# A change to a kernel

A Trainium2 kernel in Tile. Each change is traced through the code before it is run; then its result is given, and at the end why.

## The inputs

From the reference program:

~~~python
D_MODEL = 1024
BATCH = 1
SEQ = 128
DEPTH = 2
DEC_BATCH = 1
DEC_SEQ = 256
PAST_LEN = 128
GRID_W = 64
MIX_WIDTH = D_MODEL
A_WIDTH = MIX_WIDTH // 2
A_HEADS = 4
A_V_DIM = A_WIDTH // A_HEADS
A_QK_DIM = A_V_DIM // 2
B_WIDTH = MIX_WIDTH // 4
C_WIDTH = MIX_WIDTH - A_WIDTH - B_WIDTH
C_GROUPS = 4
C_GROUP_DIM = C_WIDTH // C_GROUPS
CHUNK = 128
CONV_W = 3
D_FF = 4 * D_MODEL
Q_BLOCK = 128
ROPE_BASE = 10000.0
ROPE_AXIS_DIM = A_QK_DIM // 2
IN_WIDTH = 3 * A_WIDTH + 3 * B_WIDTH + 2 * C_WIDTH
EPS = 1e-6
kernel_name = 'hybrid_diffattn_conv_chunkmlp_prefix_dit'
_drawn_inputs = setup_inputs
def setup_inputs(seed: int = 0) -> dict:
    key = jax.random.key(seed)
    ks = jax.random.split(key, 24)
    n = lambda k, s, sc: jax.random.normal(k, s, jnp.float32) * sc
    return {
        'x_prompt': n(ks[0], (BATCH, SEQ, D_MODEL), 1.0),
        'x_sample': n(ks[1], (DEC_BATCH, DEC_SEQ, D_MODEL), 1.0),
        'cache_k': n(ks[2], (DEC_BATCH, DEPTH, PAST_LEN, A_HEADS, 2 * A_QK_DIM), 1.0),
        'cache_v': n(ks[3], (DEC_BATCH, DEPTH, PAST_LEN, A_HEADS, A_V_DIM), 1.0),
        'c': n(ks[4], (DEC_BATCH, D_MODEL), 1.0),
        'c_ctx': n(ks[5], (D_MODEL,), 1.0),
        'w_mod': n(ks[6], (DEPTH, D_MODEL, 6 * D_MODEL), 0.5 * D_MODEL ** -0.5),
        'b_mod': n(ks[7], (DEPTH, 6 * D_MODEL), 0.02),
        'norm_mix': 1.0 + n(ks[8], (DEPTH, D_MODEL), 0.02),
        'norm_mlp': 1.0 + n(ks[9], (DEPTH, D_MODEL), 0.02),
        'w_in': n(ks[10], (DEPTH, D_MODEL, IN_WIDTH), D_MODEL ** -0.5),
        'lam_q1': n(ks[11], (DEPTH, A_QK_DIM), 0.1),
        'lam_k1': n(ks[12], (DEPTH, A_QK_DIM), 0.1),
        'lam_q2': n(ks[13], (DEPTH, A_QK_DIM), 0.1),
        'lam_k2': n(ks[14], (DEPTH, A_QK_DIM), 0.1),
        'subln': 1.0 + n(ks[15], (DEPTH, A_V_DIM), 0.02),
        'conv_w': n(ks[16], (DEPTH, CONV_W, B_WIDTH), CONV_W ** -0.5),
        'conv_b': n(ks[17], (DEPTH, B_WIDTH), 0.02),
        'w_s': n(ks[18], (DEPTH, C_GROUPS, CHUNK, CHUNK), CHUNK ** -0.5),
        'b_s': 1.0 + n(ks[19], (DEPTH, C_GROUPS, CHUNK), 0.02),
        'w_out': n(ks[20], (DEPTH, MIX_WIDTH, D_MODEL), MIX_WIDTH ** -0.5),
        'w_up': n(ks[21], (DEPTH, D_MODEL, D_FF), D_MODEL ** -0.5),
        'w_down': n(ks[22], (DEPTH, D_FF, D_MODEL), D_FF ** -0.5),
        'norm_final': 1.0 + n(ks[23], (D_MODEL,), 0.02),
    }
def setup_inputs(seed=0):
    import zlib
    import numpy as np
    out = dict(_drawn_inputs(seed))
    spreads = {}
    factors = {'norm_mix': 2.843,
     'norm_mlp': 4.576,
     'lam_q1': 6.32,
     'lam_k1': 6.1,
     'lam_q2': 7.442,
     'lam_k2': 8.0,
     'subln': 64.0,
     'conv_b': 24.869,
     'b_s': 25.344,
     'norm_final': 8.447,
     'cache_k': 8.0,
     'cache_v': 8.0}
    for name, (base, spread) in spreads.items():
        noise = np.random.default_rng([zlib.crc32(name.encode()), seed]).standard_normal(out[name].shape)
        drawn = base * np.exp(spread * noise) if base else spread * noise
        out[name] = __import__('jax').numpy.asarray(drawn.astype(out[name].dtype))
    for name, factor in factors.items():
        out[name] = (out[name] * factor).astype(out[name].dtype)
    return out
~~~

## The kernel

This version passes the check below.

~~~python
import heapq
import math
from contextlib import ExitStack
import concourse.bass as bass
import concourse.tile as tile
from concourse import mybir
from concourse._compat import with_exitstack
F32 = mybir.dt.float32
F32R = mybir.dt.float32r
AF = mybir.ActivationFunctionType
ALU = mybir.AluOpType
AX = mybir.AxisListType
P = 128
DM = 1024
KT = DM // P
DEPTH = 2
TP = 128
TS = 256
T = TP + TS
NH = 4
GRID_W = 64
EPS = 1e-6
FT = 4 * DM // P
HALF = FT // 2
NPRE = (3, 2)
PARTS = 4
WAIT = {
    "sums_up": (8, 7),
    "sums_down": (5, 0),
    "hid0": (1, 1),
    "hid1": (3, 3),
    "later": (4, 4),
    "later2": (4, 6),
    "spread": (2, 0),
    "final": (4, 3, 3, 3),
    "rstd": (3, 9),
    "at0": (1, 1),
    "at1": (2, 1),
    "at2": (3, 3),
    "at3": (2, 2),
    "at4": (5, 5),
    "at5": (1, 3),
    "at6": (4, 2),
    "at7": (2, 2),
    "at8": (2, 2),
    "at9": (2, 2),
    "at10": (3, 4),
    "at11": (1, 1),
    "at12": (1, 1),
    "k0": (1, 1),
    "k1": (5, 5),
    "k2": (1, 3),
    "q0": (1, 1),
    "q1": (5, 6),
    "q2": (1, 2),
    "fh0": (14, 14),
    "fh1": (2, 5),
    "fh2": (2, 2),
    "fh3": (5, 5),
    "cv0": (1, 3),
    "cv1": (2, 2),
    "cv2": (2, 3),
    "cm0": (1, 1),
    "sy": (2, 2),
    "normed": (3, 3),
    "wait_normed": (1, 12),
    "mix": (4, 4),
    "heads": (4, 1),
    "mods": (5, 0),
    "mods0": (2, 0),
    "sums": (7, 0),
    "sums0": (58, 0),
    "unit0": (24, 24),
    "head": (24, 24),
    "late": (0, 5),
    "unit": (8, 8),
}
GROUPS = ((0, 0, TP), (1, TP, T))
S_BMOD, S_NMIX, S_NMLP, S_SUBLN, S_CW, S_CB = 0, 48, 56, 64, 65, 71
S_LAYER = 73
S_FINAL = DEPTH * S_LAYER
S_ALL = S_FINAL + KT
Q0, K0, V0, GB0, GC0, XI0, U0, VS0 = 0, 512, 1024, 1536, 1792, 2048, 2304, 2560
TE = T + 2
@with_exitstack
def dit_kernel(ctx, tc, xT, cT, wmod, wmodT, wall, ck, cv, ws, lam, bs_in, small, rope, ident_in, yT, kT_out, v_out):
    nc = tc.nc
    const = ctx.enter_context(tc.tile_pool(name="const", bufs=1))
    wpool = ctx.enter_context(tc.tile_pool(name="wpool", bufs=1))
    work = ctx.enter_context(tc.tile_pool(name="work", bufs=2))
    ps = ctx.enter_context(tc.tile_pool(name="ps", bufs=1, space=bass.MemoryType.PSUM))
    ET = mybir.EngineType
    ctx.enter_context(tc.manual_schedule(engines={ET.PE, ET.Activation, ET.DVE, ET.Pool}))
    mm = nc.tensor.matmul
    ahead = wpool.tile([P, 1024], F32, tag="raw", name="raw", bufs=6)
    nc.sync.dma_start(ahead, wmod[0, 0])
    c_sb = const.tile([P, KT, 2], F32, name="c_sb")
    nc.sync.dma_start(c_sb, cT)
    ident = const.tile([P, P], F32, name="ident")
    x = const.tile([P, KT, T], F32, name="x")
    sm = const.tile([P, S_ALL], F32, name="sm")
    bs = const.tile([P, DEPTH, 2, P], F32, name="bs")
    rp = const.tile([P, 2, TS], F32, name="rp")
    ones_d = const.tile([P, P], F32, name="ones_d")
    nc.vector.memset(ones_d, 1.0 / DM)
    sel = const.tile([P, 2], F32, name="sel")
    sh = const.tile([P, KT, 32], F32, name="sh")
    nc.vector.memset(sh, 0.0)
    nc.scalar.preload_act_table_set("natural_log_exp_and_others")
    sct = const.tile([P, KT, 32], F32, name="sct")
    nc.vector.memset(sct, 0.0)
    se = const.tile([P, KT, 2], F32, name="se")
    nc.scalar.activation(se, c_sb, AF.Exp, scale=-1.0)
    nc.vector.tensor_scalar_add(se, se, 1.0)
    nc.vector.reciprocal(se, se)
    nc.vector.tensor_mul(sct[:, :, 0:2], c_sb, se)
    queue = []
    clock = [0, 0]
    def start(gen, delay=0):
        clock[1] += 1
        heapq.heappush(queue, (clock[0] + delay, clock[1], gen))
    def step():
        _, _, gen = heapq.heappop(queue)
        wait = next(gen, None)
        if wait is not None:
            start(gen, wait)
    def go(gen):
        wait = next(gen, None)
        if wait is not None:
            start(gen, wait)
    def tick(n=1):
        for _ in range(n):
            clock[0] += 1
            while queue and queue[0][0] <= clock[0]:
                step()
    def drain():
        while queue:
            clock[0] = max(clock[0], queue[0][0])
            step()
    def once(f, *args):
        f(*args)
        yield from ()
    def steps(gen, n, every):
        for i in range(n):
            next(gen, None)
            if i < n - 1:
                yield every
    ready = []
    state = {"chunk": 0}
    def raw_chunk(src):
        r = wpool.tile([P, 1024], F32, tag="raw", name="raw", bufs=6)
        nc.sync.dma_start(r, src)
        return r
    def refill(r=None):
        i = state["chunk"]
        if i == wall.shape[0]:
            return
        state["chunk"] = i + 1
        if r is None:
            r = raw_chunk(wall[i])
        hi = wpool.tile([P, 1024], F32R, tag="whi", name="whi", bufs=4)
        lo = wpool.tile([P, 1024], F32R, tag="wlo", name="wlo", bufs=4)
        ready.append((hi, lo))
        nc.scalar.copy(hi, r)
        yield 2
        nc.vector.tensor_sub(lo, r, hi.bitcast(F32))
    def chunk():
        return ready.pop(0)
    def acc_tile(name="acc"):
        return ps.tile([P, 512], F32, tag="acc", name=name, bufs=4)
    def misc_tile(name="misc"):
        return ps.tile([P, 512], F32, tag="misc", name=name, bufs=3)
    def temp(name):
        return work.tile([P, T], F32, name=name, tag="tA", bufs=4)
    def mm3(out, w, a, wsl, asl, first, last):
        (wh, wl), (ah, al) = w, a
        mm(out, wh[wsl], ah[asl], start=first, stop=False)
        mm(out, wh[wsl], al[asl], start=False, stop=False)
        mm(out, wl[wsl], ah[asl], start=False, stop=last)
    modv = [const.tile([P, 6, KT, 2], F32, name=f"modv{d}") for d in range(DEPTH)]
    amix = [const.tile([P, KT, 2], F32, name=f"amix{d}") for d in range(DEPTH)]
    amlp = [const.tile([P, KT, 2], F32, name=f"amlp{d}") for d in range(DEPTH)]
    def mod_done(d, v, base, dts=slice(0, KT)):
        def column(o):
            c = sm[:, d * S_LAYER + o + dts.start : d * S_LAYER + o + dts.stop]
            return c.unsqueeze(2).to_broadcast([P, dts.stop - dts.start, 2])
        nc.vector.tensor_add(modv[d][:, v, dts], base[:, dts], column(S_BMOD + v * KT))
        if v in (1, 4):
            nc.vector.scalar_tensor_tensor(
                (amix if v == 1 else amlp)[d][:, dts],
                modv[d][:, v, dts],
                1.0,
                column(S_NMIX if v == 1 else S_NMLP),
                ALU.add,
                ALU.mult,
            )
    def mod_products():
        for i, (d, v) in enumerate(MOD_PE):
            pm = ps.tile([P, 256], F32, tag="mod", name="pm", bufs=1)
            tr = work.tile([P, KT, 32], F32, name="tr", tag="rtmp", bufs=1)
            n = per = PARTS if i == 0 else 1
            width = 256 // n
            for f in range(n):
                own = slice(f * width, f * width + width)
                for q in range(KT // per):
                    w = ahead if (i, f, q) == (0, 0, 0) else raw_chunk(wmod[i, f * KT // per + q])
                    for k in range(per):
                        kt = q * per + k
                        for j in range(4):
                            mm(
                                pm[32 * j : 32 * j + 32, own],
                                sct[:, kt, :],
                                w[:, (4 * k + j) * width : (4 * k + j + 1) * width],
                                start=(kt == 0),
                                stop=(kt == KT - 1),
                            )
                    yield
                dts = slice(f * KT // n, (f + 1) * KT // n)
                nc.vector.transpose(tr[:, dts].rearrange("p a b -> p (a b)"), pm[:, own])
                mod_done(d, v, tr[:, :, 0:2], dts)
                yield
    hh = const.tile([P, KT, TE], F32R, name="hh")
    hl = const.tile([P, KT, TE], F32R, name="hl")
    cb = const.tile([P, 2, DM], F32, name="cb")
    rows = const.tile([P, 256], F32R, name="rows")
    pick = const.tile([P, 4, 2], F32R, name="pick")
    def spread_silu():
        part = work.tile([P, 2, KT, 32], F32, name="part", tag="e")
        hr = work.tile([P, KT, 2], F32R, name="hr", bufs=1)
        nc.gpsimd.memset(part[:, 0], 0.0)
        nc.scalar.copy(hr, sct[:, :, 0:2])
        nc.vector.tensor_copy(part[:, 0, :, 0:2], hr.bitcast(F32))
        nc.vector.tensor_sub(part[:, 0, :, 2:4], sct[:, :, 0:2], hr.bitcast(F32))
        nc.vector.transpose(*(part[:, i].rearrange("p a b -> p (a b)") for i in (1, 0)))
        nc.scalar.copy(rows, part[:, 1].rearrange("p a b -> p (a b)"))
        ident4 = ident.rearrange("p (j g) -> p j g", j=4)
        nc.vector.tensor_add(pick, ident4[:, :, 0:2], ident4[:, :, 2:4])
        nc.vector.reduce_sum(sel, ident.rearrange("p (j g) -> p g j", j=4)[:, 0:2], axis=AX.X)
        yield
        for g in range(2):
            out = cb[:, g].rearrange("p (k j c) -> p j k c", k=KT, j=4)
            for j in (0, 2):
                pb = misc_tile("pb")
                for i in range(2):
                    mm(pb[:, 256 * i : 256 * i + 256], pick[:, j + i, g : g + 1].to_broadcast([P, P]), rows, start=True, stop=True)
                nc.scalar.copy(out[:, j : j + 2], pb.rearrange("p (j k c) -> p j k c", j=2, k=KT))
                yield
    def mod_sums():
        for i, (d, v) in enumerate(MOD_DVE):
            mr = work.tile([P, KT, 2], F32, name="mr", bufs=2)
            for dt in range(KT):
                w = raw_chunk(wmodT[i, dt])
                for g in range(2):
                    junk = work.tile([P, DM], mybir.dt.bfloat16, name="junk", bufs=1)
                    nc.vector.scalar_tensor_tensor(
                        junk, w, 1.0, cb[:, g], ALU.mult, ALU.mult, accum_out=mr[:, dt, g : g + 1]
                    )
                    if (dt, g) == (KT - 1, 1):
                        mod_done(d, v, mr)
                    yield
    products = mod_products()
    sums = mod_sums()
    stat = {}
    def stat_tile(dt, eng=nc.gpsimd):
        sq = temp("sq")
        nc.scalar.activation(sq, x[:, dt, :], AF.Square)
        if dt == 0:
            stat["sq0"] = sq
        elif dt == 1:
            stat["acc"] = work.tile([P, T], F32, name="sacc", bufs=1)
            nc.vector.scalar_tensor_tensor(stat["acc"], stat["sq0"], 8.0 * EPS, sq, ALU.add, ALU.add)
        else:
            eng.tensor_add(stat["acc"], stat["acc"], sq)
    def rsqrt_refined(y, a, ms):
        nc.vector.tensor_mul(a, y, y)
        nc.vector.scalar_tensor_tensor(a, a, -0.5, ms, ALU.mult, ALU.mult)
        nc.vector.scalar_tensor_tensor(y, a, 1.5, y, ALU.add, ALU.mult)
    def rstd_of_x():
        pm = misc_tile("pstat")
        mm(pm[:, 0:T], ones_d, stat["acc"], start=True, stop=True)
        y = stat["rstd"] = work.tile([P, T], F32, name="rstd", bufs=1)
        yield 2
        nc.scalar.activation(y, pm[:, 0:T], AF.Ln)
        nc.scalar.activation(y, y, AF.Exp, scale=-0.5)
        yield 2
        a = work.tile([P, T], F32, name="rtmp", tag="rtmp", bufs=1)
        rsqrt_refined(y, a, pm[:, 0:T])
    def normed(scale, shift, every):
        def times(dt):
            t = temp("t")
            for g, a, b in GROUPS:
                nc.vector.scalar_tensor_tensor(
                    t[:, a:b], x[:, dt, a:b], scale[:, dt, g : g + 1], stat["rstd"][:, a:b], ALU.mult, ALU.mult
                )
            return t
        t = times(0)
        for dt in range(KT):
            for g, a, b in GROUPS:
                nc.scalar.activation(hh[:, dt, a:b], t[:, a:b], AF.Identity, bias=shift[:, dt, g : g + 1])
            ahead = times(dt + 1) if dt + 1 < KT else None
            for g, a, b in GROUPS:
                nc.vector.scalar_tensor_tensor(
                    hl[:, dt, a:b], t[:, a:b], shift[:, dt, g : g + 1], hh[:, dt, a:b].bitcast(F32),
                    ALU.add, ALU.subtract,
                )
            t = ahead
            if dt + 1 < KT:
                yield every
    def scaled_high(dt, scale):
        for g, a, b in GROUPS:
            nc.scalar.activation(hh[:, dt, a:b], x[:, dt, a:b], AF.Identity, scale=scale[:, dt, g : g + 1])
    def scaled_low(dt, scale):
        for g, a, b in GROUPS:
            nc.vector.scalar_tensor_tensor(
                hl[:, dt, a:b], x[:, dt, a:b], scale[:, dt, g : g + 1], hh[:, dt, a:b].bitcast(F32),
                ALU.mult, ALU.subtract,
            )
    def shift_columns(shift):
        nc.scalar.copy(hh[:, :, T:TE], shift)
        nc.vector.tensor_sub(hl[:, :, T:TE], shift, hh[:, :, T:TE].bitcast(F32))
    def residual(dt, pacc, gate):
        for g, a, b in GROUPS:
            nc.vector.scalar_tensor_tensor(
                x[:, dt, a:b], pacc[:, a:b], gate[:, dt, g : g + 1], x[:, dt, a:b], ALU.mult, ALU.add
            )
    def final_scale(dt, cols=slice(0, T)):
        xs = x[:, dt, cols]
        nc.scalar.activation(xs, xs, AF.Identity, scale=sm[:, S_FINAL + dt : S_FINAL + dt + 1])
    def finish_x(dt, pacc, gate, scale, last=False):
        residual(dt, pacc, gate)
        if scale is not None:
            yield 1
            scaled_high(dt, scale)
            yield 1
            scaled_low(dt, scale)
            stat_tile(dt)
        elif last:
            yield 1
            stat_tile(dt)
            final_scale(dt)
    def proj_tiles(a, n=1, cols=T, name="acc", order=tuple(range(KT)), later=0, make=acc_tile):
        w = [chunk() for _ in range(n)]
        pt = [make(name) for _ in range(n)]
        for i0, kt in enumerate(order):
            for i in range(n):
                mm3(pt[i][:, 0:cols], w[i], a, (slice(None), slice(kt * P, kt * P + P)),
                    (slice(None), kt, slice(0, cols)), i0 == 0, i0 == KT - 1)
                tick()
        for _ in range(n):
            start(refill(), later) if later else go(refill())
        return pt if n > 1 else pt[0]
    def proj_tokens(a, width):
        n = 512 // width
        acc = [acc_tile("nat") for _ in range(-(-3 // n))]
        out = [acc[i // n][:, i % n * width : (i % n + 1) * width] for i in range(3)]
        per = 1024 // width
        for c in range(KT // per):
            wh, wl = chunk()
            for i in range(per):
                kt = c * per + i
                cols = slice(i * width, i * width + width)
                for tt in range(T // P):
                    ah = a[0][:, kt, tt * P : tt * P + P]
                    al = a[1][:, kt, tt * P : tt * P + P]
                    o = out[tt]
                    mm(o, ah, wh[:, cols], start=(kt == 0 and tt % n == 0), stop=False)
                    mm(o, ah, wl[:, cols], start=False, stop=False)
                    mm(o, al, wh[:, cols], start=False, stop=(kt == KT - 1 and (tt % n == n - 1 or tt == 2)))
                    if width == 512 or tt < 2:
                        tick(1 if tt < 2 else 2)
            go(refill())
        return out
    def shift_products(raws, bias, t0, t1):
        n = t1 - t0
        pb = misc_tile("psh")
        for r in range(2):
            for j in range(4):
                kt = 4 * r + j
                mm(pb[32 * j : 32 * j + 32, 0 : n * P], sh[:, kt, :], raws[:, t0:t1, kt * P : kt * P + P],
                   start=(r == 0), stop=(r == 1))
        yield 2
        sb = work.tile([P, 512], F32, name="shb", tag="e")
        nc.scalar.copy(sb[:, 0 : n * P], pb[:, 0 : n * P])
        yield 2
        po = misc_tile("psb")
        for i in range(n):
            mm(po[:, 2 * i : 2 * i + 2], sb[:, i * P : i * P + P], sel, start=True, stop=True)
        yield 2
        nc.vector.tensor_copy(bias[:, t0:t1], po[:, 0 : 2 * n].rearrange("p (i g) -> p i g", g=2))
    z = const.tile([P, T + 3], F32, name="z")
    nc.gpsimd.memset(z, 0.0)
    ZSEG = ((0, TP, 1), (TP, T, 2))
    KSEG = ((0, 0, TP, 0), (1, TP, T, 2 * TP))
    neg_lam = const.tile([P, DEPTH], F32, name="neg_lam")
    subg = const.tile([P, DEPTH], F32, name="subg")
    def lambdas(d):
        li = 0.8 - 0.6 * math.exp(-0.3 * d)
        lv = work.tile([P, 4, 64], F32, name="lv", tag="e")
        nc.sync.dma_start(lv, lam[d])
        yield 2
        pr = work.tile([P, 2, 64], F32, name="lpr", bufs=1)
        nc.vector.tensor_mul(pr, lv[:, 0::2, :], lv[:, 1::2, :])
        s2 = work.tile([P, 2], F32, name="ls", bufs=1)
        nc.vector.reduce_sum(s2, pr, axis=AX.X)
        nc.scalar.activation(s2, s2, AF.Exp)
        yield 1
        nc.vector.tensor_sub(neg_lam[:, d : d + 1], s2[:, 1:2], s2[:, 0:1])
        nc.vector.tensor_scalar_add(neg_lam[:, d : d + 1], neg_lam[:, d : d + 1], -li)
        s = d * S_LAYER + S_SUBLN
        nc.vector.tensor_scalar_mul(subg[:, d : d + 1], sm[:, s : s + 1], 1.0 - li)
    for d in range(DEPTH):
        lay = d * S_LAYER
        wt = {name: waits[d] for name, waits in WAIT.items() if len(waits) == DEPTH}
        a = (hh, hl)
        bias = work.tile([P, 2 * NPRE[d], 2], F32, name=f"bias{d}", bufs=1)
        def evict(i):
            h = i // 2
            if i % 2 == 0:
                for g, s0, s1, off in KSEG:
                    nc.vector.tensor_mul(k_t[:, h, off : off + s1 - s0], pre[i][:, s0:s1], stat["rstd"][:, s0:s1])
            else:
                nc.vector.scalar_tensor_tensor(
                    q_t[:, h], pre[i][:, 0:T], 0.125, stat["rstd"], ALU.mult, ALU.mult
                )
        def mixer_tiles():
            mix = wpool.tile([P, HALF * T], F32, tag="hidL", name="mix")
            return (
                mix[:, 0:1152].rearrange("p (h t) -> p h t", h=3),
                mix[:, 1152:2688].rearrange("p (h t) -> p h t", h=3),
                mix[:, 2688:4224].rearrange("p (n c) -> p n c", n=3),
                mix[:, 4224:4736],
                mix[:, 4736:5248].rearrange("p (g t) -> p g t", g=NH),
                mix[:, 5248:6016].rearrange("p (n c) -> p n c", n=3),
            )
        if d == 0:
            raws = wpool.tile([P, 2 * NPRE[d], 1024], F32, tag="hidH", name="raws")
            w2 = [refill(raws[:, i]) for i in range(2 * NPRE[d])]
            spread = spread_silu()
            def load_raw(i):
                nc.sync.dma_start(raws[:, i], wall[i])
            def split(i):
                next(w2[i])
                next(w2[i], None)
            def scaled(dt):
                scaled_high(dt, amix[d])
                scaled_low(dt, amix[d])
            def load_x(dt):
                nc.sync.dma_start(x[:, dt], xT[:, dt])
            next(products)
            nc.sync.dma_start(sm, small)
            next(products)
            load_raw(0)
            load_x(0)
            load_x(1)
            for i in range(1, 4):
                load_raw(i)
            nc.sync.dma_start(ident, ident_in)
            next(w2[0])
            next(products)
            next(w2[0], None)
            for dt in range(2):
                scaled(dt)
            for i in range(1, 4):
                split(i)
            pre = [acc_tile("pkq") for _ in range(4)]
            w4 = [chunk() for _ in range(4)]
            def pre_step(j, kt):
                mm3(pre[j][:, 0:T], w4[j], a, (slice(None), slice(kt * P, kt * P + P)),
                    (slice(None), kt, slice(0, T)), kt == 0, kt == KT - 1)
                tick()
            for f in range(PARTS - 1):
                for s in range(8):
                    pre_step(s // 2, 2 * f + s % 2)
                    if s in ((5, 6), (0, 2), (0, 1))[f]:
                        next(products)
                for dt in (2 * f + 2, 2 * f + 3):
                    load_x(dt)
                if f == PARTS - 2:
                    for i in (4, 5):
                        load_raw(i)
                next(products)
                for dt in (2 * f + 2, 2 * f + 3):
                    scaled(dt)
                for dt in (2 * f, 2 * f + 1):
                    stat_tile(dt, eng=nc.vector)
                if f == 0:
                    next(spread)
            for dt in (KT - 2, KT - 1):
                stat_tile(dt, eng=nc.vector)
            def shifted():
                yield from steps(products, KT + 1, 2)
                nc.vector.tensor_copy(sh[:, :, 0:2], modv[0][:, 0])
                yield wt["wait_normed"]
                yield from normed(amix[d], modv[d][:, 0], wt["normed"])
            start(shifted(), 1)
            start(steps(spread, 4, 3), wt["spread"])
            start(rstd_of_x(), wt["rstd"])
            q_t, k_t, v_t, cv_t, wsT, vsn = mixer_tiles()
            for k in (4, 5):
                start(w2[k], 4 * k - 14)
            for i in range(4):
                start(once(evict, i), 10 + i)
            for j in range(4):
                for kt in (KT - 2, KT - 1):
                    pre_step(j, kt)
            for _ in range(2):
                start(refill(), wt["later2"])
            for i in (4, 5):
                pre.append(proj_tiles(a, 1, T, "pkq", later=wt["later"], make=misc_tile if i == 4 else acc_tile))
                evict(i)
        else:
            q_t, k_t, v_t, cv_t, wsT, vsn = mixer_tiles()
            start(rstd_of_x(), wt["rstd"])
            pre = proj_tiles(a, 2, TE, "pkq")
            def evict_all(i):
                nc.vector.tensor_copy(bias[:, i], pre[i][:, T:TE])
                evict(i)
            for i in range(2):
                start(once(evict_all, i), 1 + i)
            def norm_part():
                yield wt["wait_normed"]
                yield from normed(amix[d], modv[d][:, 0], wt["normed"])
            start(norm_part())
            for i in (2, 3):
                pre.append(proj_tiles(a, 1, TE, "pkq", later=wt["later"]))
                evict_all(i)
        def split_y(i, yf):
            nc.scalar.copy(y[:, 0, i], yf)
            yield wt["sy"]
            nc.vector.tensor_sub(y[:, 1, i], yf, y[:, 0, i].bitcast(F32))
        LO, HI = slice(0, 64), slice(64, 128)
        parts = {}
        def rope_apply(t):
            rt = work.tile([P, 2, TS], F32, name="rt", tag="rope", bufs=1)
            s, t1 = rt[:, 0], rt[:, 1]
            nc.vector.stream_shuffle(s, t, [(i + 16) % 32 for i in range(32)])
            nc.gpsimd.tensor_mul(t1, t, rp[:, 0])
            nc.gpsimd.tensor_mul(s, s, rp[:, 1])
            nc.gpsimd.tensor_add(t, t1, s)
        def keys(h):
            k = k_t[:, h % 3]
            nc.sync.dma_start(k[:, TP : 2 * TP], ck[d, h])
            nc.sync.dma_start(kT_out[d, h], k[:, 0:TP])
            yield wt["k0"]
            rope_apply(k[:, 2 * TP :])
            yield wt["k1"]
            kh = work.tile([P, 2, T], F32R, name="kh")
            kl = work.tile([P, T], F32R, name="kl")
            parts[h] = [kh, kl]
            for c, own in enumerate((LO, HI)):
                nc.scalar.copy(kh[own, c], k[own, TP:])
            yield wt["k2"]
            for c, (own, other) in enumerate(((LO, HI), (HI, LO))):
                nc.scalar.copy(kh[other, c], k[own, TP:])
                nc.vector.tensor_sub(kl[own], k[own, TP:], kh[own, c].bitcast(F32))
        def queries(h):
            q = q_t[:, h % 3]
            yield wt["q0"]
            rope_apply(q[:, TP:T])
            yield wt["q1"]
            qs = work.tile([P, 2, TS], F32R, name="qs")
            parts[h].append(qs)
            for c, own in enumerate((LO, HI)):
                nc.scalar.copy(qs[own, c], q[own, TP:T])
            yield wt["q2"]
            for c, (own, other) in enumerate(((LO, HI), (HI, LO))):
                nc.vector.tensor_sub(qs[other, c], q[own, TP:T], qs[own, c].bitcast(F32))
        def first_heads():
            for h in range(NPRE[d]):
                if h != 1:
                    if d == 0:
                        yield from shift_products(raws, bias, 2 * h, 2 * h + 4 - h)
                    qb = bias[:, 2 * h + 1 : 2 * h + 4 - h : 2]
                    nc.vector.tensor_scalar_mul(qb, qb, 0.125)
                if h == 2:
                    yield wt["fh0"]
                for g, s0, s1, off in KSEG:
                    kk = k_t[:, h, off : off + s1 - s0]
                    nc.scalar.activation(kk, kk, AF.Identity, bias=bias[:, 2 * h, g : g + 1])
                go(keys(h))
                yield wt["fh1"]
                for g, s0, s1, off in KSEG:
                    qq = q_t[:, h, s0:s1]
                    nc.scalar.activation(qq, qq, AF.Identity, bias=bias[:, 2 * h + 1, g : g + 1])
                yield wt["fh2"]
                go(queries(h))
                yield wt["fh3"]
        def later_heads():
            for h in range(NPRE[d], NH):
                pk = proj_tiles(a, name="pk")
                for g, s0, s1, off in KSEG:
                    nc.scalar.copy(k_t[:, h % 3, off : off + s1 - s0], pk[:, s0:s1])
                go(keys(h))
                pq = proj_tiles(a, name="pq")
                nc.scalar.mul(q_t[:, h % 3], pq[:, 0:T], 0.125)
                go(queries(h))
        at_tiles = {}
        def attention(h, u):
            nk = TP if u == 0 else T
            kh, kl, qs = parts[h]
            sc = [misc_tile("sc") for c in range(2)]
            for c in range(2):
                r = slice(64 * c, 64 * c + 64)
                if u == 0:
                    mm(sc[c][:, 0:TP], q_t[r, h % 3, 0:TP], k_t[r, h % 3, 0:TP], start=True, stop=True)
                else:
                    cols = slice((u - 1) * P, u * P)
                    mm(sc[c][:, 0:T], qs[:, c, cols], kh[:, c], start=True, stop=False)
                    mm(sc[c][:, 0:T], qs[r, c, cols], kl[r], start=False, stop=True)
            yield wt["at0"]
            nm = work.tile([P, 2], F32, name="nm")
            for c in range(2):
                nc.vector.tensor_reduce(nm[:, c : c + 1], sc[c][:, 0:nk], AX.X, ALU.max, negate=True)
            yield wt["at1"]
            e = work.tile([P, 2, T], F32, name="e", tag="e")
            s = work.tile([P, 2], F32, name="s")
            for c in range(2):
                nc.scalar.activation(
                    e[:, c, 0:nk], sc[c][:, 0:nk], AF.Exp, bias=nm[:, c : c + 1], accum_out=s[:, c : c + 1]
                )
            yield wt["at2"]
            nc.vector.reciprocal(s, s)
            nc.vector.tensor_scalar_mul(s[:, 1:2], s[:, 1:2], neg_lam[:, d : d + 1])
            nc.scalar.mul(e[:, 1, 0:nk], e[:, 1, 0:nk], s[:, 1:2])
            yield wt["at3"]
            nc.vector.scalar_tensor_tensor(e[:, 0, 0:nk], e[:, 0, 0:nk], s[:, 0:1], e[:, 1, 0:nk], ALU.mult, ALU.add)
            yield wt["at4"]
            pt = misc_tile("pt")
            for j in range(nk // P):
                nc.tensor.transpose(pt[:, j * P : j * P + P], e[:, 0, j * P : j * P + P], ident)
            yield wt["at5"]
            if u == 0:
                at_tiles[h] = (
                    work.tile([P, P], F32, name="atp"),
                    work.tile([P, 3, TS], F32, name="ats"),
                )
            atp, ats = at_tiles[h]
            if u == 0:
                nc.scalar.copy(atp, pt[:, 0:P])
            else:
                nc.scalar.copy(ats[:, :, (u - 1) * P : u * P], pt[:, 0:T].rearrange("p (j q) -> p j q", j=3))
            if u < 2:
                return
            yield wt["at6"]
            cols = slice(h * P, h * P + P)
            po = acc_tile("po")
            tiles = [(0, ((atp, v_t[:, 0, cols]),))]
            for i in range(2):
                vals = (cv_t[:, cols], v_t[:, 1, cols], v_t[:, 2, cols])
                tiles.append((i + 1, tuple((ats[:, j, i * P : i * P + P], vv) for j, vv in enumerate(vals))))
            for i, pairs in tiles:
                for j, (at, vv) in enumerate(pairs):
                    mm(po[:, i * P : i * P + P], at, vv, start=(j == 0), stop=(j == len(pairs) - 1))
            yield wt["at7"]
            o = work.tile([P, 3, P], F32, name="o", bufs=1)
            ms = work.tile([P, 3], F32, name="ms", bufs=1)
            for i in range(3):
                nc.scalar.activation(o[:, i], po[:, i * P : i * P + P], AF.Square, accum_out=ms[:, i : i + 1])
            yield wt["at8"]
            nc.vector.tensor_scalar(ms, ms, 1.0 / P, EPS, ALU.mult, ALU.add)
            r = work.tile([P, 3], F32, name="r", bufs=1)
            nc.scalar.activation(r, ms, AF.Ln)
            nc.scalar.activation(r, r, AF.Exp, scale=-0.5)
            yield wt["at9"]
            ra = work.tile([P, 3], F32, name="ra", bufs=1)
            rsqrt_refined(r, ra, ms)
            nc.vector.tensor_mul(
                o, po[:, 0:T].rearrange("p (i c) -> p i c", i=3), r.unsqueeze(2).to_broadcast([P, 3, P])
            )
            yield wt["at10"]
            pt = acc_tile("pot")
            for i in range(3):
                nc.tensor.transpose(pt[:, i * P : i * P + P], o[:, i], ident)
            yield wt["at11"]
            g = subg[:, d : d + 1]
            nc.scalar.activation(y[:, 0, h], pt[:, 0:T], AF.Identity, scale=g)
            yield wt["at12"]
            nc.vector.scalar_tensor_tensor(
                y[:, 1, h], pt[:, 0:T], g, y[:, 0, h].bitcast(F32), ALU.mult, ALU.subtract
            )
        def conv_input(ct, gc, px, cz):
            for s0, s1, off in ZSEG:
                nc.vector.tensor_mul(z[:, s0 + off : s1 + off], px[:, s0:s1], gc[:, s0:s1])
            yield wt["cv0"]
            w = lambda i: sm[:, lay + S_CW + 2 * i + ct : lay + S_CW + 2 * i + ct + 1]
            b = sm[:, lay + S_CB + ct : lay + S_CB + ct + 1]
            nc.scalar.activation(cz, z[:, 0 : T + 1], AF.Identity, bias=b, scale=w(0))
            yield wt["cv1"]
            for i in (1, 2):
                nc.vector.scalar_tensor_tensor(cz, z[:, i : T + 1 + i], w(i), cz, ALU.mult, ALU.add)
        def conv_output(ct, pb, cz):
            yf = temp("yf")
            for s0, s1, off in ZSEG:
                nc.vector.tensor_mul(yf[:, s0:s1], pb[:, s0:s1], cz[:, s0 + off - 1 : s1 + off - 1])
            yield wt["cv2"]
            yield from split_y(NH + ct, yf)
        def conv(ct):
            pg = proj_tiles(a, name="pgc")
            gc = work.tile([P, T], F32, name="gc", tag="tB", bufs=2)
            nc.scalar.copy(gc, pg[:, 0:T])
            px = proj_tiles(a, name="pxi")
            cz = work.tile([P, T + 1], F32, name="cz", tag="tB", bufs=2)
            go(conv_input(ct, gc, px, cz))
            pb = proj_tiles(a, name="pgb")
            go(conv_output(ct, pb, cz))
        def chunk_mix(ct, mx):
            pm = misc_tile("pmix")
            for g2 in range(2):
                g = 2 * ct + g2
                for i in range(3):
                    mm(pm[64 * g2 : 64 * g2 + 64, i * P : i * P + P], vsn[:, i, 64 * g : 64 * g + 64], wsT[:, g, :],
                       start=True, stop=True)
            yield wt["cm0"]
            nc.vector.tensor_add(
                mx, pm[:, 0:T].rearrange("p (a b) -> p a b", a=3),
                bs[:, d, ct].unsqueeze(1).to_broadcast([P, 3, P]),
            )
        def chunk_mlp(ct):
            mx = work.tile([P, 3, P], F32, name="mx", tag="tB", bufs=2)
            start(chunk_mix(ct, mx), wt["mix"])
            pu = proj_tiles(a, name="pu")
            yf = temp("yf")
            nc.vector.tensor_mul(yf, pu[:, 0:T], mx.rearrange("p a b -> p (a b)"))
            start(split_y(NH + 2 + ct, yf), 1)
        if d == 0:
            nc.sync.dma_start(rp, rope)
        nc.sync.dma_start(cv_t, cv[d])
        nc.sync.dma_start(wsT, ws[d])
        start(first_heads(), wt["heads"])
        if d == 0:
            nc.sync.dma_start(bs, bs_in)
            for i in range(DEPTH):
                start(lambdas(i), 4 + 4 * i)
            start(steps(products, 3 * KT + 3, wt["mods"]), wt["mods0"])
            start(steps(sums, 2 * KT, wt["sums"]), wt["sums0"])
        def units(h):
            for u in range(3):
                go(attention(h, u))
                yield wt["unit"]
        for h in range(NH):
            start(units(h), wt["unit0"] + wt["head"] * h + (wt["late"] if h > 1 else 0))
        nat = proj_tokens(a, 512)
        for i, pt in enumerate(nat):
            nc.scalar.copy(v_t[:, i, :], pt)
        nc.sync.dma_start(v_out[d], v_t[:, 0, :])
        y = wpool.tile([P, 2, KT, T], F32R, tag="hidH", name="y")
        if d == 0:
            conv(0)
        later_heads()
        for ct in range(1 - d, 2):
            conv(ct)
        nat = proj_tokens(a, 256)
        for i, pt in enumerate(nat):
            nc.scalar.copy(vsn[:, i, :], pt)
        for ct in range(2):
            chunk_mlp(ct)
        shift_columns(modv[d][:, 3])
        ya = (y[:, 0], y[:, 1])
        for i0 in range(0, KT, 2):
            outs = proj_tiles(ya, 2, T, "po2", (4, 5, 6, 0, 1, 2, 7, 3))
            for i in range(2):
                go(finish_x(i0 + i, outs[i], modv[d][:, 2], amlp[d]))
        if d == 1:
            start(steps(sums, 2 * KT, wt["sums_up"]), 2)
        for f in range(2):
            if d == 0:
                start(steps(sums, 16, wt["sums_up"]), 2)
            ah = wpool.tile([P, HALF, T], F32R, tag="hidH", name="ah")
            al = wpool.tile([P, HALF, T], F32R, tag="hidL", name="al")
            def hidden(i, pt, wait=0):
                if wait:
                    yield wait
                r = temp("relu")
                ub = work.tile([P, 2], F32, name="ub")
                nc.vector.tensor_copy(ub, pt[:, T:TE])
                nc.vector.tensor_mul(r, pt[:, 0:T], stat["rstd"])
                yield wt["hid0"]
                for g, s0, s1 in GROUPS:
                    nc.scalar.activation(r[:, s0:s1], r[:, s0:s1], AF.Relu, bias=ub[:, g : g + 1])
                nc.scalar.activation(r, r, AF.Square)
                nc.scalar.copy(ah[:, i], r)
                yield wt["hid1"]
                nc.vector.tensor_sub(al[:, i], r, ah[:, i].bitcast(F32))
            if f == 0:
                pts = proj_tiles(a, 2, TE, "pup")
                go(rstd_of_x())
                for i, pt in enumerate(pts):
                    go(hidden(i, pt, 5 + 2 * i))
            for i in range(2 - 2 * f, HALF):
                go(hidden(i, proj_tiles(a, 1, TE, "pup")))
            last = f == 1 and d + 1 == DEPTH
            if f == 1 and not last:
                shift_columns(modv[d + 1][:, 0])
            if d == 0:
                start(steps(sums, 24, wt["sums_down"]), 2)
            def down(pt, w, c, cols):
                for k in range(8):
                    kt = c * 8 + k
                    mm3(pt[:, cols], w, (ah, al), (slice(None), slice(k * P, k * P + P)),
                        (slice(None), kt, cols), kt == 0, kt == HALF - 1)
                    tick()
            for dt in range(KT - 1 if last else KT):
                pt = acc_tile("pdn")
                for c in range(2):
                    down(pt, chunk(), c, slice(0, T))
                    go(refill())
                go(finish_x(dt, pt, modv[d][:, 5], amix[d + 1] if f == 1 and not last else None, last))
    gate = modv[DEPTH - 1][:, 5]
    y = work.tile([P, T], F32, name="rstd", bufs=1)
    newton = work.tile([P, T], F32, name="rtmp", tag="rtmp", bufs=1)
    def finish_part(dt, group, pt):
        g, a, b = group
        cols = slice(a, b)
        nc.vector.scalar_tensor_tensor(
            x[:, dt, cols], pt[:, cols], gate[:, dt, g : g + 1], x[:, dt, cols], ALU.mult, ALU.add
        )
        yield 1
        sq = temp("sq")
        nc.scalar.activation(sq[:, cols], x[:, dt, cols], AF.Square)
        yield wf[0]
        pm = misc_tile("pstat")
        mm(pm[:, cols], ones_d, stat["acc"][:, cols], start=True, stop=False)
        mm(pm[:, cols], ones_d, sq[:, cols], start=False, stop=True)
        yield wf[1]
        nc.scalar.activation(y[:, cols], pm[:, cols], AF.Ln)
        nc.scalar.activation(y[:, cols], y[:, cols], AF.Exp, scale=-0.5)
        final_scale(dt, cols)
        yield wf[2]
        rsqrt_refined(y[:, cols], newton[:, cols], pm[:, cols])
        for k in range(0, KT, 2):
            eng = nc.gpsimd if k == 4 else nc.vector
            xs = x[:, k : k + 2, cols]
            eng.tensor_mul(xs, xs, y[:, cols].unsqueeze(1).to_broadcast([P, 2, b - a]))
            nc.sync.dma_start(yT[k : k + 2, :, cols].rearrange("k p t -> p k t"), xs)
            yield wf[3]
    w = [chunk() for _ in range(2)]
    wf = WAIT["final"]
    for group in reversed(GROUPS):
        pt = acc_tile("pdn")
        for c in range(2):
            down(pt, w[c], c, slice(*group[1:]))
        go(finish_part(KT - 1, group, pt))
    drain()
MOD_PE = ((0, 1), (0, 0), (0, 2), (0, 3), (0, 4))
MOD_DVE = ((0, 5), (1, 1), (1, 0), (1, 2), (1, 3), (1, 4), (1, 5))
_OUTS = [((KT, P, T), "float32"), ((DEPTH, NH, P, TP), "float32"), ((DEPTH, TP, 512), "float32")]
def _tiles(w, cols):
    import numpy as np
    return np.ascontiguousarray(w[:, cols : cols + P].reshape(KT, P, P).transpose(1, 0, 2)).reshape(P, 1024)
def _pack(inp):
    import numpy as np
    A = {k: np.asarray(v) for k, v in inp.items()}
    xt = np.concatenate([A["x_prompt"][0], A["x_sample"][0]], 0).T
    out = {"xT": xt.reshape(KT, P, T).transpose(1, 0, 2)}
    out["cT"] = np.stack([A["c_ctx"], A["c"][0]], 1).reshape(KT, P, 2).transpose(1, 0, 2)
    wm = A["w_mod"].reshape(DEPTH, KT, P, 6, KT, 4, 32)
    mods = [wm[d, :, :, v].transpose(0, 1, 3, 2, 4).reshape(KT, P, 1024) for d, v in MOD_PE]
    d, v = MOD_PE[0]
    first = wm[d, :, :, v].reshape(KT // PARTS, PARTS, P, PARTS, KT // PARTS, 4, 32).transpose(3, 0, 2, 1, 5, 4, 6)
    mods[0] = first.reshape(KT, P, 1024)
    out["wmod"] = np.stack(mods)
    wm = A["w_mod"].reshape(DEPTH, DM, 6, KT, P)
    out["wmodT"] = np.stack([wm[d, :, v].transpose(1, 2, 0) for d, v in MOD_DVE])
    chunks = []
    for d in range(DEPTH):
        w = A["w_in"][d]
        kq = [_tiles(w, base + h * P) for h in range(NH) for base in (K0, Q0)]
        wv = w[:, V0 : V0 + 512].reshape(4, 2, P, 512).transpose(0, 2, 1, 3)
        convs = [[_tiles(w, base + ct * P) for base in (GC0, XI0, GB0)] for ct in range(2)]
        n = 2 * NPRE[d]
        chunks += kq[:n] + list(wv.reshape(4, P, 1024))
        if d == 0:
            chunks += convs[0] + kq[n:] + convs[1]
        else:
            chunks += kq[n:] + convs[0] + convs[1]
        wv = w[:, VS0 : VS0 + 256].reshape(2, 4, P, 256).transpose(0, 2, 1, 3)
        chunks += list(wv.reshape(2, P, 1024))
        for ct in range(2):
            chunks.append(_tiles(w, U0 + ct * P))
        for i in range(KT):
            chunks.append(_tiles(A["w_out"][d], i * P))
        for f in range(2):
            for i in range(HALF):
                chunks.append(_tiles(A["w_up"][d], (f * HALF + i) * P))
            for dt in range(KT):
                for c in range(2):
                    r0 = f * 2048 + c * 1024
                    chunks.append(_tiles(A["w_down"][d][r0 : r0 + 1024], dt * P))
    out["wall"] = np.stack(chunks)
    out["ck"] = A["cache_k"][0].transpose(0, 2, 3, 1)
    out["cv"] = A["cache_v"][0].reshape(DEPTH, P, 512)
    out["ws"] = A["w_s"].transpose(0, 3, 1, 2)
    small = np.zeros((P, S_ALL), np.float32)
    lam = np.stack([A[n] for n in ("lam_q1", "lam_k1", "lam_q2", "lam_k2")], 1)
    out["lam"] = np.broadcast_to(lam[:, None], (DEPTH, P, 4, 64))
    out["bs"] = np.repeat(A["b_s"].reshape(DEPTH, 2, 2, P), 64, 2).transpose(2, 0, 1, 3)
    col = lambda v: v.reshape(-1, P).T
    for d in range(DEPTH):
        o = d * S_LAYER
        small[:, o + S_BMOD : o + S_BMOD + 48] = col(A["b_mod"][d])
        small[:, o + S_NMIX : o + S_NMIX + 8] = col(A["norm_mix"][d])
        small[:, o + S_NMLP : o + S_NMLP + 8] = col(A["norm_mlp"][d])
        small[:, o + S_SUBLN] = A["subln"][d]
        small[:, o + S_CW : o + S_CW + 6] = col(A["conv_w"][d])
        small[:, o + S_CB : o + S_CB + 2] = col(A["conv_b"][d])
    small[:, S_FINAL:] = col(A["norm_final"])
    out["small"] = small
    inv = (10000.0 ** (-np.arange(0, 32, 2, dtype=np.float32) / np.float32(32))).astype(np.float32)
    tok = np.arange(TS)
    ang = np.stack([(tok // GRID_W).astype(np.float32)[None] * inv[:, None],
                    (tok % GRID_W).astype(np.float32)[None] * inv[:, None]])
    cos, sin = np.cos(ang), np.sin(ang)
    cs = np.stack([cos, cos], 1).reshape(64, TS)
    sn = np.stack([-sin, sin], 1).reshape(64, TS)
    out["rope"] = np.stack([np.tile(cs, (2, 1)), np.tile(sn, (2, 1))], 1).astype(np.float32)
    out["ident"] = np.eye(P, dtype=np.float32)
    return {k: np.ascontiguousarray(v) for k, v in out.items()}
def kernel(**inputs):
    import numpy as np
    import concourse.bacc as bacc
    from concourse.bass_utils import run_bass_kernel_spmd
    packed = _pack(inputs)
    nc = bacc.Bacc("TRN2", target_bir_lowering=False, num_devices=1)
    arrays, args = {}, []
    for name, a in packed.items():
        arrays[f"in_{name}_dram"] = a
        args.append(nc.dram_tensor(f"in_{name}_dram", a.shape, mybir.dt.from_np(a.dtype), kind="ExternalInput").ap())
    for i, (shape, dtype) in enumerate(_OUTS):
        args.append(nc.dram_tensor(f"out_{i}_dram", shape, mybir.dt.from_np(np.dtype(dtype)), kind="ExternalOutput").ap())
    with tile.TileContext(nc) as tc:
        dit_kernel(tc, *args)
    r = run_bass_kernel_spmd(nc, [arrays], core_ids=[0]).results[0]
    y = r["out_0_dram"].reshape(DM, T).T
    y_prompt = np.ascontiguousarray(y[:TP])[None]
    y_sample = np.ascontiguousarray(y[TP:])[None]
    new_k = np.ascontiguousarray(r["out_1_dram"].transpose(0, 3, 1, 2))[None]
    new_v = r["out_2_dram"].reshape(1, DEPTH, TP, NH, P)
    return y_prompt, y_sample, new_k, new_v
~~~

## The check

Each version is built for the chip and then run in the instruction-level simulator with its race detector on. The run must end, and the outputs must be finite and agree with the reference within bounds. A version can fail by a data race, a semaphore race, a deadlock, NaN or inf, wrong values, a read of memory that it has not written, or a refusal by the build. The simulator fills memory that was never written with NaN and refuses most reads of bytes that still belong to an earlier tile. Tile gives a tile its slot at its first write; tiles of one tag take their slots in the order in which the code first writes them, while other ready work may be reordered; a deadlock over slots is found when the kernel is built. The race detector takes semaphore waits and drains, with what follows from them, as order. Queue order serves between TensorE's matmuls and transposes, except in the row-tile case below; on another engine it does not order a compute instruction's write after an earlier compute instruction's read, whatever the distance. It also counts as data races, when nothing orders them, two engines on one PSUM bank and 32-partition quadrant, reads included; two matmuls from different row tiles of one tiling mode into one bank and quadrant; and two Pool instructions in which different Q7 cores both read or both write the same 16 partitions, the cores being counted from each operand's start partition. A wait on an engine's compute instruction covers its earlier compute instructions. Most reads of SBUF or PSUM bytes last written under another tensor's name are refused, padding included.

## Change 1, to the kernel above

~~~diff
--- before.py
+++ after.py
@@ -22,7 +22,7 @@
 EPS = 1e-6
 FT = 4 * DM // P
 HALF = FT // 2
-NPRE = (3, 2)
+NPRE = (3, 3)
 PARTS = 4
 WAIT = {
     "sums_up": (8, 7),
@@ -53,7 +53,7 @@
     "q0": (1, 1),
     "q1": (5, 6),
     "q2": (1, 2),
-    "fh0": (14, 14),
+    "fh0": (14, 24),
     "fh1": (2, 5),
     "fh2": (2, 2),
     "fh3": (5, 5),
@@ -63,7 +63,7 @@
     "cm0": (1, 1),
     "sy": (2, 2),
     "normed": (3, 3),
-    "wait_normed": (1, 12),
+    "wait_normed": (1, 28),
     "mix": (4, 4),
     "heads": (4, 1),
     "mods": (5, 0),
@@ -521,7 +521,7 @@
                 yield wt["wait_normed"]
                 yield from normed(amix[d], modv[d][:, 0], wt["normed"])
             start(norm_part())
-            for i in (2, 3):
+            for i in range(2, 2 * NPRE[d]):
                 pre.append(proj_tiles(a, 1, TE, "pkq", later=wt["later"]))
                 evict_all(i)
         def split_y(i, yf):
@@ -920,7 +920,7 @@
     import concourse.bacc as bacc
     from concourse.bass_utils import run_bass_kernel_spmd
     packed = _pack(inputs)
-    nc = bacc.Bacc("TRN2", target_bir_lowering=False, num_devices=1)
+    nc = bacc.Bacc("TRN2", target_bir_lowering=False, num_devices=1, dynamic_dma_scratch_size=4096)
     arrays, args = {}, []
     for name, a in packed.items():
         arrays[f"in_{name}_dram"] = a
~~~

### Trace

1. Diff, in order.
   - `NPRE` layer 1 goes 2→3: `bias1` becomes [P,6,2], `_pack` order changes, `later_heads` covers only head 3.
   - `fh0` layer 1 goes 14→24, a delay taken only at h == 2.
   - `wait_normed` layer 1 goes 12→28: when `hh`/`hl` are rewritten.
   - The pre loop runs i = 2..5 and uses `acc`, `whi`, `wlo`.
   - `dynamic_dma_scratch_size=4096` alters the descriptor reserve.

2. Chunk order. Layer 1 packs `kq[:6]`, four V chunks, `kq[6:]` (two), then six conv chunks. The code pops 2+4, then 4, then 2 (head 3), then 6. The orders agree and the total is unchanged.

3. Does `normed` overwrite `hh` before the pre products read it? Count ticks from `start(norm_part())`. It steps at 1 and first writes dt=0 at 29, then every 3: 32, 35, up to 50. The projections occupy 32 ticks. The one for i=5 emits kt=0 at clock 24 and kt=1 at 25, before 29 and 32. `proj_tokens` reads kt=0 at 32, kt=1 at 36 and kt=7 at 60, after 29, 32 and 50. The values are right.

4. Bias and storage. `evict_all` fills `bias[:, 0..5]`. At h=0, `qb` is columns 1 and 3; at h=2 it is `5:6:2`, column 5. `k_t` and `q_t` have three head places, so head 2 fits. Each pre `acc` tile is evicted at once. Deferred refills come 4 ticks later and leave two ready pairs at worst.

5. Scratch. Every DMA is issued by `nc.sync`, which is HWDGE; the Trainium skill's DMA page places the descriptor ring on the SWDGE path only. The bias growth is 16 bytes.

6. Tags `kh`, `kl`, `qs` have two slots. In which order are they first written now? Let C be the clock at `start(first_heads(), 1)` in layer 1. Head 0 keys start at C+1. With fh1=5, fh2=2, fh3=5, head 1 starts at C+13 and the h=2 pass at C+25. The `fh0` wait moves `keys(2)` to C+49. With k0=1 and k1=5, `nc.scalar.copy(kh[own, c], ...)` for head 2 comes at C+55.

7. Head 3: `proj_tokens(a, 512)` takes 8×4 = 32 ticks and `pk` takes 8, so `go(keys(3))` is at C+40 and its `kh` copy at C+46. The first-write order is therefore head 0, 1, 3, 2. Head 3 takes head 0's slot, whose last reader is `attention(0, 2)` at C+24+16 = C+40; that closes.

8. Head 2 at C+55 needs head 1's slot. `units(1)` starts at C+48, so its score matmuls are at C+48, C+56 and C+64. The last reader of head 1's `kh` is emitted at C+64, nine ticks after the copy that needs the slot. ACT is in manual order, so everything emitted later on ACT stands behind that copy.

9. Can PE still reach the C+64 matmuls? They need two of the three `misc` slots.
   - `attention(1, 1)` takes two for `sc` at C+56. They are freed by its `Exp` on ACT at 56+1+1 = C+58.
   - `attention(1, 0)` takes the third for `pt` at 48+1+1+3+2+5 = C+60. It is freed by the ACT copy at C+63.

   All three releases lie on ACT behind the C+55 copy. That copy waits for the C+64 matmuls, and those wait for a slot released by the C+58 `Exp`. This is a closed cycle.

10. Does the same count condemn the previous version? There, head 2 came from `later_heads` with `kh` at C+46. Head 3's `pk` ended at C+56, putting its `kh` at C+62, also ahead of C+64. But the `Exp` at C+58 was already emitted, so two `misc` slots were free and PE could reach the reader. That resolves the count: early by two ticks is harmless, early by nine spans the `Exp`.

11. Remaining places. `qs` for head 3 is written at C+55 and for head 2 at 49+7+1+6 = C+63, after C+58, so it adds no separate cycle. Head 2's units start at C+77, after all three entries of `parts[2]` exist. Layer 0 keeps its delays: its `conv(0)` pushes head 3's `kh` to C+70, after head 1's last read at C+64.

12. Weighing. Indices, chunk order and the `hh` rewrite hold. The inverted `kh` allocation makes ACT wait on a PE reader that itself needs later ACT work, and emission order fixes this on every schedule. The forecast is a deadlock over slots, found when the kernel is built.

Verdict before the run: it deadlocks (chance of passing: 10 in 100).

### Result

The version deadlocked.

~~~text
DeadlockException: Deadlock detected!
Tile raw_5981 (needed by I-5982, InstDMACopy from kernel.py::152) is waiting for a slot of tag 'raw' (without tag= or offset=, a tile's tag is its name) of pool 'wpool' (bufs=6); all of that tag's slots are held by raw_5571, raw_5662, raw_5723, raw_5775, raw_5847, raw_5912.
Tile kh_5556 (needed by I-5558, InstTensorCopy from kernel.py::551) is waiting for a slot of tag 'kh' (without tag= or offset=, a tile's tag is its name) of pool 'work' (bufs=2); all of that tag's slots are held by kh_5295, kh_5474.
If the tiles on a line above must be live at the same time, raise bufs= for their tag or give some of them another tag.
  line 930, in kernel: with tile.TileContext(nc) as tc:
~~~

## Trying a fix

Steps 6 to 9 hold. kh_5556, needed by I-5558, is head 2's; kh_5295 and kh_5474 are heads 1 and 3. The six raw tiles await weight copies behind I-5558, so raw_5981 is a consequence. Head 3 must follow head 2; layer 0's conv(0) placement supplies that.

~~~diff
--- before.py
+++ after.py
@@ -745,9 +745,7 @@
         nc.sync.dma_start(v_out[d], v_t[:, 0, :])
         y = wpool.tile([P, 2, KT, T], F32R, tag="hidH", name="y")
-        if d == 0:
-            conv(0)
+        conv(0)
         later_heads()
-        for ct in range(1 - d, 2):
-            conv(ct)
+        conv(1)
         nat = proj_tokens(a, 256)
         for i, pt in enumerate(nat):
@@ -870,8 +868,5 @@
         n = 2 * NPRE[d]
         chunks += kq[:n] + list(wv.reshape(4, P, 1024))
-        if d == 0:
-            chunks += convs[0] + kq[n:] + convs[1]
-        else:
-            chunks += kq[n:] + convs[0] + convs[1]
+        chunks += convs[0] + kq[n:] + convs[1]
         wv = w[:, VS0 : VS0 + 256].reshape(2, 4, P, 256).transpose(0, 2, 1, 3)
         chunks += list(wv.reshape(2, P, 1024))
~~~

Layer 1's conv(0) adds 24 ticks, so head 3's kh copy moves to C+70. Head 2 at C+55 takes head 0's slot, free after C+40; head 3 takes head 1's after C+64. The qs writes fall at C+63 and C+79, also in head order. Packing follows the new pops, and normed ends at C+18, before conv(0). No storage is added. The remaining risk is another slot or space fault that the deadlock hid. Chance of passing: 83 in 100.

The patched version read memory that it had not written, or went out of bounds.

~~~text
RuntimeError: Attempt to read data for sbuf tensor y_5377 (id: 780) accessed memory that's potentially conflicting with
  - ah_3593 (line 766, id: 524)
~~~

### A second try, on top of the first

The run shows that the slot deadlock is gone and that it hid a second fault of the change. The message says that a read of y_5377 meets bytes last written as ah_3593. From C, layer 1's output projection starts at 32+24+16+24+16+16 = C+128, 16 ticks sooner than before, since `later_heads` has one head less. Its order reads `y[:, :, 3]` last, at C+142. Head 3's units start at 24+72+5 = C+101; `attention(3, 2)` starts at C+117 and its waits sum to 28 before the high part and 29 before the low: C+145 and C+146. The matmuls are emitted before those writes. Both writes must come at least four ticks sooner. The layer 1 `late` of 5 is unneeded slack, and layer 0 runs this same order with 0.

~~~diff
--- before.py
+++ after.py
@@ -73,5 +73,5 @@
     "unit0": (24, 24),
     "head": (24, 24),
-    "late": (0, 5),
+    "late": (0, 0),
     "unit": (8, 8),
 }
~~~

Head 3's writes to `y` come at C+140 and C+141, before the read at C+142. Heads 2 and 3 start at C+72 and C+96, after their last `qs` writes at C+65 and C+81. Heads 0 and 1 stay, so the `kh` slots stay closed; every head is 24 ticks apart, as in layer 0. The margin is one tick, and the `misc` and `e` tiles rotate at layer 0's spacing. A further hidden fault remains possible. Chance of passing: 87 in 100.

The patched version passed the check.

The run confirms that both faults are gone for the check; no run tested `late` alone, and the patched version was not run on a chip. The patch cures them. It gives up layer 1's earlier order of `conv(0)` and the five-tick delay; `NPRE` = 3 and `fh0` = 24 stay. "Head 3 must follow head 2" is too strong: by the same count a third `kh` slot would also break the wait, though no run tried it. "Both writes must come at least four ticks sooner": the high part needs three.

## Why change 1 failed

The first rule is that a rotating tile waits for its slot at its first write, and nothing written later on that engine in manual order can pass it. It rests on the check's text and on `tc.manual_schedule`. Before the change head 3's copy came at C+62, after the `Exp` at C+58, so PE could still reach the C+64 reader.

The second fault is one of order in the code. A read depends on writes that the code emits before it; one emitted ahead of its producer finds what the bytes held earlier, here those of `ah`. No semaphore that Tile places can mend that, since Tile takes the dependency from the order of the code. The counts in the generators' `yield` waits are thus part of correctness.

Before the change `later_heads` ran two heads in layer 1. The output projection then began at C+144 and first read `y[:, :, 3]` at C+158, well after head 3's writes at C+145 and C+146.

On a chip. The build stops while the instructions are being ordered, so no program exists and nothing reaches a chip.

The trace in hindsight. The forecast of a deadlock was right. Steps 6 to 9 decided it. One false step, harmless: step 4, "Each pre `acc` tile is evicted at once"; tiles 0 and 1 are queued through `start(once(evict_all, i), 1 + i)`, one and two ticks later. Step 9 followed only the `misc` slots and left out the weight refills, whose ACT copies are blocked as well. It also left out `attention(0, 2)`: its copy into `ats` is written at C+55 just after the blocked copy, and its `po` matmuls read `ats` at C+57, so by the count PE already stops there, before the `misc` slots matter. Step 10's account of the earlier version agrees with its pass. The trace did not count when the output projection reads `y`, so it missed the second fault, which the first try's forecast missed too; the patched version mends both. The message settles that `kh` runs out of slots; which heads hold them rests on the recount.

To carry over. When a delay or a split of heads changes in a manually ordered kernel, recount the order of first writes for each rotating tag, then check whether the slot's last reader needs later work from the engine that waits for the slot. Recount also each delayed write against the first read of its result, since less work between them brings the read forward.
